# A change to a kernel

A Trainium2 kernel in Tile. Each change is traced through the code before it is run; then its result is given, and at the end why.

## The inputs

From the reference program:

~~~python
D_MODEL = 1024
BATCH = 1
SEQ = 1024
DEPTH = 2
ROPE_THETA = 10000.0
QBLOCK = 128
NORM_EPS = 1e-6
NEG_INF = -1e30
MLA_HEADS = 8
MLA_Q_LORA = 384
MLA_KV_LORA = 256
MLA_NOPE = 64
MLA_ROPE = 32
MLA_V = 64
SWA_HEADS = 8
SWA_KV_HEADS = 2
SWA_HD = 64
SWA_WINDOW = 128
DIFF_HEADS = 4
DIFF_HD = 64
FOX_HEADS = 8
FOX_HD = 64
FORGET_BIAS_MEAN = 3.0
EVEN_WIDTH = MLA_HEADS * MLA_V + SWA_HEADS * SWA_HD
ODD_WIDTH = DIFF_HEADS * 2 * DIFF_HD + FOX_HEADS * FOX_HD
EVEN_SPLITS = [MLA_Q_LORA, MLA_KV_LORA, MLA_ROPE, SWA_HEADS * SWA_HD,
               SWA_KV_HEADS * SWA_HD, SWA_KV_HEADS * SWA_HD, EVEN_WIDTH]
ODD_SPLITS = [DIFF_HEADS * 2 * DIFF_HD, DIFF_HEADS * 2 * DIFF_HD, DIFF_HEADS * 2 * DIFF_HD,
              FOX_HEADS * FOX_HD, FOX_HEADS * FOX_HD, FOX_HEADS * FOX_HD, FOX_HEADS, ODD_WIDTH]
EVEN_IN = sum(EVEN_SPLITS)
ODD_IN = sum(ODD_SPLITS)
kernel_name = 'hybrid_mla_swa_diff_fox_block'
_drawn_inputs = setup_inputs
def setup_inputs(seed: int = 0) -> dict:
    key = jax.random.key(seed)
    ks = jax.random.split(key, 20)
    n_even = (DEPTH + 1) // 2
    n_odd = DEPTH // 2
    def nrm(k, shape, std):
        return std * jax.random.normal(k, shape, jnp.float32)
    return {
        'x': nrm(ks[0], (BATCH, SEQ, D_MODEL), 1.0),
        'c': nrm(ks[1], (BATCH, D_MODEL), 1.0),
        'w_ada': nrm(ks[2], (DEPTH, D_MODEL, 3 * D_MODEL), 0.5 * D_MODEL ** -0.5),
        'b_ada': nrm(ks[3], (DEPTH, 3 * D_MODEL), 0.01),
        'g_pre': 1.0 + nrm(ks[4], (DEPTH, D_MODEL), 0.02),
        'g_post': 1.0 + nrm(ks[5], (DEPTH, D_MODEL), 0.02),
        'ev_w_in': nrm(ks[6], (n_even, D_MODEL, EVEN_IN), D_MODEL ** -0.5),
        'ev_q_norm': 1.0 + nrm(ks[7], (n_even, MLA_Q_LORA), 0.02),
        'ev_kv_norm': 1.0 + nrm(ks[8], (n_even, MLA_KV_LORA), 0.02),
        'ev_w_uq': nrm(ks[9], (n_even, MLA_Q_LORA, MLA_HEADS * (MLA_NOPE + MLA_ROPE)), MLA_Q_LORA ** -0.5),
        'ev_w_ukv': nrm(ks[10], (n_even, MLA_KV_LORA, MLA_HEADS * (MLA_NOPE + MLA_V)), MLA_KV_LORA ** -0.5),
        'ev_sinks': nrm(ks[11], (n_even, SWA_HEADS), 0.5),
        'ev_w_out': nrm(ks[12], (n_even, EVEN_WIDTH, D_MODEL), EVEN_WIDTH ** -0.5),
        'od_w_in': nrm(ks[13], (n_odd, D_MODEL, ODD_IN), D_MODEL ** -0.5),
        'od_forget_bias': FORGET_BIAS_MEAN + nrm(ks[14], (n_odd, FOX_HEADS), 0.5),
        'od_lambda': nrm(ks[15], (n_odd, 4, DIFF_HD), 0.1),
        'od_subln': 1.0 + nrm(ks[16], (n_odd, 2 * DIFF_HD), 0.02),
        'od_w_out': nrm(ks[17], (n_odd, ODD_WIDTH, D_MODEL), ODD_WIDTH ** -0.5),
    }
def setup_inputs(seed=0):
    import zlib
    import numpy as np
    out = dict(_drawn_inputs(seed))
    spreads = {}
    factors = {'b_ada': 3.006,
     'g_pre': 5.278,
     'g_post': 6.526,
     'ev_q_norm': 8.0,
     'ev_kv_norm': 8.0,
     'ev_sinks': 8.0,
     'od_subln': 8.0}
    for name, (base, spread) in spreads.items():
        noise = np.random.default_rng([zlib.crc32(name.encode()), seed]).standard_normal(out[name].shape)
        drawn = base * np.exp(spread * noise) if base else spread * noise
        out[name] = __import__('jax').numpy.asarray(drawn.astype(out[name].dtype))
    for name, factor in factors.items():
        out[name] = (out[name] * factor).astype(out[name].dtype)
    return out
~~~

## The kernel

This version passes the check below. Parts that the changes do not touch are left out, as marked.

~~~python
import math
from contextlib import ExitStack
import numpy as np
import concourse.bass as bass
import concourse.tile as tile
from concourse import mybir
from concourse._compat import with_exitstack
F32 = mybir.dt.float32
F32R = mybir.dt.float32r
BF16 = mybir.dt.bfloat16
AF = mybir.ActivationFunctionType
ALU = mybir.AluOpType
# ... lines 13 to 15 left out
BIG = 3.0e38
EPS = 1e-6
C = 512
LAM_INIT = 0.8 - 0.6 * math.exp(-0.3 * 1)
# ... lines 20 to 26 stand in the diff
        self.sb = ctx.enter_context(tc.tile_pool(name="sb", bufs=1))
        self.ps = ctx.enter_context(tc.tile_pool(name="ps", bufs=1, space=PSUM))
        self.dr = ctx.enter_context(tc.tile_pool(name="dr", bufs=1, space=DRAM))
        self.sb2 = None
# ... lines 31 to 33 left out
        self.ogd = d("ogd", [2, 8, 2, 128, C])
        self.gd = d("gd", [8, 2, 128, C])
        self.qd = d("qd", [4, 128, 1024])
        self.qrd = d("qrd", [2, 128, 1024])
        self.kd = d("kd", [4, 128, 1024])
        self.krd = d("krd", [32, 1024])
# ... lines 40 to 45 stand in the diff
        return pool.tile(shape, dt, name=f"{tag}_{self.n}", tag=tag, bufs=bufs or self.BUFS[tag])
    def tmp(self):
        return self.t("t", [128, C])
    def hl(self, tag):
        return self.t(tag, [128, C], F32R), self.t(tag, [128, C], F32R)
    def const(self, name, shape, dt=F32):
        return self.sb.tile(shape, dt, name=name, tag=name, bufs=1)
    PS = dict(S=2, pt=1, pj=2, o=1)
# ... lines 54 to 61 stand in the diff
        (lo_eng or nc.vector).tensor_tensor(out=lo, in0=src, in1=hi.bitcast(F32), op=ALU.subtract)
    def weight(self, ap, nk, m=128):
        nc = self.nc
        raw = self.t("wr", [128, 8, 128])
        hi = self.t("wh", [128, 8, 128], F32R)
        lo = self.t("wl", [128, 8, 128], F32R)
# ... lines 68 to 78 stand in the diff
                nxt = load(jobs[n + 1])
            for k0, nk, src, use in parts:
                both = self.psum("S") if dense else None
                for i, ch in enumerate(src):
                    p = both[:m, i * C:i * C + C] if dense else self.psum("pj")[:m]
                    for kc in range(nk):
                        sh, sl = src[ch][kc]
                        k = k0 + kc
                        nc.tensor.matmul(p, wh[:, k, :m], sh, start=(kc == 0), stop=False)
# ... lines 88 to 94 stand in the diff
        for x in tiles:
            s = self.tmp()
            nc.scalar.activation(s, x, AF.Square)
            if a is None:
                a = s
# ... lines 100 to 110 stand in the diff
        nc.scalar.activation(r, r, AF.Exp, scale=-0.5)
        nc.vector.tensor_tensor(out=w, in0=v, in1=r, op=ALU.mult)
        nc.vector.tensor_tensor(out=w, in0=w, in1=r, op=ALU.mult)
        nc.vector.tensor_scalar(w, w, -0.5, 1.5, op0=ALU.mult, op1=ALU.add)
        nc.vector.tensor_tensor(out=r, in0=r, in1=w, op=ALU.mult)
        return r
    def setup(self):
        nc, I = self.nc, self.I
# ... lines 119 to 126 left out
        nc.scalar.activation(th, self.v_c, AF.Tanh, scale=0.5)
# ... lines 128 to 131 left out
    def setup2(self):
        nc, I = self.nc, self.I
# ... lines 134 to 137 left out
        self.mask = self.const("mask", [128, 1024], BF16)
        nc.vector.memset(self.mask[:, :896], 0.0)
        nc.vector.tensor_copy(self.mask[:, 896:], tri[:, 128:256])
        self.smask = self.const("smask", [128, 256], BF16)
# ... lines 142 to 144 left out
        self.nsink = self.const("nsink", [128, 8])
# ... lines 146 to 148 left out
        l2 = self.t("sm8", [128, 8], bufs=1, pool=self.sb)
        for i in range(2):
# ... lines 151 to 153 left out
            nc.vector.tensor_reduce(out=l2[:, i:i + 1], in_=pr, axis=mybir.AxisListType.X, op=ALU.add)
        nc.scalar.activation(l2[:, 0:2], l2[:, 0:2], AF.Exp)
        self.nlam = self.const("nlam", [128, 1])
# ... lines 157 to 163 stand in the diff
        nc.sync.dma_start(self.rs, I["rs"])
    def ada(self, l, lo, hi, acc, raw):
        nc = self.nc
        n = (hi - lo) * 128
        a = acc()[:, :n]
        for kc in range(8):
# ... lines 170 to 182 left out
        for e in range(lo, hi, 4):
            m = self.mod[l][:, e:e + 4]
            if e // 8 == 1:
                nc.vector.scalar_tensor_tensor(out=m, in0=m, scalar=1.0, in1=self.v_gpre[:, l * 8 + e - 8:l * 8 + e - 4],
# ... lines 187 to 193 stand in the diff
            yield from self.ada(l, lo, lo + 4, slot, slot)
    def pre_norm(self, l, xs, r):
        nc = self.nc
        h = []
        for kc, x in enumerate(xs):
# ... lines 199 to 206 left out
    def rope(self, p, ch):
        nc = self.nc
        cs = slice(ch * C, ch * C + C)
# ... lines 210 to 217 left out
        return z
    def gate(self, p, dst):
        nc = self.nc
# ... lines 221 to 235 stand in the diff
        return pt
    def v_split(self, src, ch, V, heads, eng):
        nc = self.nc
        src = src.rearrange("p (b h d) -> p b h d", b=4, h=heads)
        hi = V[:, ch * 4:ch * 4 + 4, :, 0, :]
# ... lines 241 to 249 stand in the diff
        k0, k1 = keys
        o = 0
        while k0 < k1:
# ... lines 253 to 256 left out
            dst = S[:, o:o + w]
# ... lines 258 to 262 left out
            k0 = e
# ... lines 264 to 266 left out
    def soft(self, S, n, add, scale, init=BIG):
        nc = self.nc
        nm, l = self.small(), self.small()
        nc.vector.tensor_tensor_reduce(out=S[:, :n], in0=S[:, :n], in1=add, scale=-scale, scalar=init,
                                       op0=ALU.add, op1=ALU.min, accum_out=nm)
        P = self.t("p", [128, 1024])
        nc.scalar.activation(P[:, :n], S[:, :n], AF.Exp, bias=nm, scale=-1.0, accum_out=l)
        return P, l, nm
    def normalise(self, P, l, n):
        nc = self.nc
        r = self.small()
        nc.vector.reciprocal(r, l)
        nc.vector.tensor_scalar(P[:, :n], P[:, :n], r, None, op0=ALU.mult)
    def turn(self, blocks):
        nc = self.nc
        pt = self.psum("pt")
        for n, b in enumerate(blocks):
            nc.tensor.transpose(pt[:, n * 128:n * 128 + 128], b, self.ident)
        w = 128 * len(blocks)
        hi, lo = self.t("pt_h", [128, C], F32R), self.t("pt_l", [128, C], F32R)
        self.split(hi[:, :w], lo[:, :w], pt[:, :w])
        return hi, lo
    def pv64(self, o, V, h, kb, hi, lo, cols, qcols, start, stop):
        nc = self.nc
        w = V[:, kb, h].rearrange("p a d -> p (a d)")
        nc.tensor.matmul(o[:, qcols], w, hi[:, cols], start=start, stop=False)
        nc.tensor.matmul(o[:, qcols], w, lo[:, cols], start=False, stop=stop)
    def pv128(self, o, V, h, kb, hi, lo, cols, qcols, start, stop):
        nc = self.nc
# ... lines 296 to 353 stand in the diff
            z = self.tmp()
            self.nc.sync.dma_start(z, self.vd[n, ch])
            self.v_split(z, ch, V, 2, self.nc.gpsimd)
# ... lines 357 to 387 stand in the diff
        def qrope(w):
# ... lines 389 to 395 stand in the diff
                    t0, t1 = self.tmp(), self.tmp()
                    nc.vector.tensor_tensor(out=t0, in0=za, in1=ms[:, cs], op=ALU.mult)
                    nc.gpsimd.tensor_tensor(out=t1, in0=zb, in1=ms[:, cs], op=ALU.mult)
                    nc.vector.tensor_tensor(out=za, in0=za, in1=mc[:, cs], op=ALU.mult)
                    nc.gpsimd.tensor_tensor(out=zb, in0=zb, in1=mc[:, cs], op=ALU.mult)
                    nc.vector.tensor_tensor(out=za, in0=za, in1=t1, op=ALU.subtract)
                    nc.vector.tensor_tensor(out=zb, in0=zb, in1=t0, op=ALU.add)
# ... lines 403 to 425 stand in the diff
            g = self.tmp()
# ... lines 427 to 488 stand in the diff
        diff = u < 4
        heads = 1 if diff else 2
# ... lines 491 to 494 left out
        def qk(name):
            def use(ch, p):
                hi, lo = self.hl("qk")
                tiles(name)[ch] = (hi, lo)
                self.split(hi, lo, self.rope(p, ch) if diff else p)
            return use
# ... lines 501 to 507 stand in the diff
            tiles("g")[ch] = t
        e = u % 4
# ... lines 510 to 550 stand in the diff
        state = {}
        def use(ch, p):
            z, a, f = self.tmp()[:8], self.tmp()[:8], self.tmp()[:8]
# ... lines 554 to 560 left out
            nc.vector.tensor_tensor_scan(f, a, z, 0.0 if ch == 0 else last, op0=ALU.mult, op1=ALU.add)
            if ch == 0:
                nc.vector.tensor_copy(last, f[:, C - 1:C])
# ... lines 564 to 587 stand in the diff
        for u in range(8):
            raw = self.tmp()
# ... lines 590 to 593 left out
        acc = self.t("qk", [128, C])
        def use(_, p):
            y = self.t("qk", [128, C])
# ... lines 597 to 603 stand in the diff
        yield from self.project([(self.I["wout"][l, ft], 8, 128, [(0, 8, {ch: src}, use)]) for ft in range(8)], dense)
        self.acc = acc
# ... lines 606 to 614 left out
    @staticmethod
    def drain(g):
# ... lines 617 to 641 stand in the diff
        for c in a:
            yield c
            n += 1
            if n % every == 0:
                next(b, None)
    def run(self):
        nc, I = self.nc, self.I
# ... lines 649 to 651 left out
        with self.tc.tile_pool(name="early", bufs=1) as early:
            rs, xs = [], []
# ... lines 654 to 660 left out
            raw = lambda: self.t("raw", [128, 2048], bufs=5, pool=early)
            acc = lambda: self.t("acc", [128, 2048], bufs=1, pool=early)
            load_x(0)
            self.drain(self.ada(0, 0, 16, acc, raw))
# ... lines 665 to 667 left out
            rs.append(self.rstd(self.square_sum(xs[1], nc.gpsimd), 1024))
            h.append(self.pre_norm(0, xs[1], rs[1]))
# ... lines 670 to 677 stand in the diff
                dst[ch] = (hi, lo)
# ... lines 679 to 713 stand in the diff
        to_odd(1)
        units = [self.odd_unit(u, h) for u in range(8)]
        units[3][0].append(lambda chs: self.forget_sums(h))
# ... lines 717 to 731 stand in the diff
        self.drain(second)
        self.residual(1, ys[1], self.x1d, self.out)
# ... lines 734 to 755 left out
    fb = np.zeros((128, 1), f)
# ... lines 757 to 786 left out
    out["rs"] = np.tile(np.concatenate([-s.T, s.T]), (2, 1)).astype(f)
    c, s = _rope(32)
    out["mc"] = np.tile(c.T, (8, 1)).astype(f)
    out["ms"] = np.tile(s.T, (8, 1)).astype(f)
    out["mk"] = np.tile(np.concatenate([-s.T, s.T]), (4, 1)).astype(f)
# ... lines 792 to 811 left out
~~~

## The check

Each version is built for the chip and then run in the instruction-level simulator with its race detector on. The run must end, and the outputs must be finite and agree with the reference within bounds. A version can fail by a data race, a semaphore race, a deadlock, NaN or inf, wrong values, a read of memory that it has not written, or a refusal by the build. The simulator fills memory that was never written with NaN and refuses most reads of bytes that still belong to an earlier tile. Tile gives a tile its slot at its first write; tiles of one tag take their slots in the order in which the code first writes them, while other ready work may be reordered; a deadlock over slots is found when the kernel is built. The race detector takes semaphore waits and drains, with what follows from them, as order. Queue order serves between TensorE's matmuls and transposes, except in the row-tile case below; on another engine it does not order a compute instruction's write after an earlier compute instruction's read, whatever the distance. It also counts as data races, when nothing orders them, two engines on one PSUM bank and 32-partition quadrant, reads included; two matmuls from different row tiles of one tiling mode into one bank and quadrant; and two Pool instructions in which different Q7 cores both read or both write the same 16 partitions, the cores being counted from each operand's start partition. A wait on an engine's compute instruction covers its earlier compute instructions. Most reads of SBUF or PSUM bytes last written under another tensor's name are refused, padding included.

## Change 1, to the kernel above

~~~diff
--- before.py
+++ after.py
@@ -20,7 +20,7 @@
 SC64 = 64 ** -0.5
 SC96 = 96 ** -0.5
 class Trunk:
-    BUFS = dict(h=32, wr=2, wh=2, wl=2, qk=24, ad=2, v=2, p=3, pt_h=2, pt_l=2, g=4, t=6, x8=3, sm=24, oe=1)
+    BUFS = dict(h=32, wr=2, wh=2, wl=2, qk=20, ad=2, v=2, p=5, pt_h=2, pt_l=2, g=4, t=8, x8=2, sm=24)
     def __init__(self, ctx, tc, I, out):
         self.tc, self.nc, self.I, self.out = tc, tc.nc, I, out
         self.ctx = ctx
@@ -40,6 +40,7 @@
         self.vd = d("vd", [5, 2, 128, C])
         self.fd = d("fd", [8, 1024])
     EARLY = ("h", "wr", "wh", "wl", "t", "x8", "sm", "ad")
+    PE = mybir.EngineType.PE
     def t(self, tag, shape, dt=F32, bufs=None, pool=None):
         self.n += 1
         pool = pool or (self.sb if tag in self.EARLY else self.sb2)
@@ -54,8 +55,8 @@
     def psum(self, tag):
         self.n += 1
         return self.ps.tile([128, 1024 if tag == "S" else C], F32, name=f"{tag}_{self.n}", tag=tag, bufs=self.PS[tag])
-    def small(self):
-        return self.t("sm", [128, 1])
+    def small(self, n=1):
+        return self.t("sm", [128, 4])[:, :n]
     def split(self, hi, lo, src, lo_eng=None):
         nc = self.nc
         nc.scalar.activation(hi, src, AF.Copy)
@@ -68,11 +69,12 @@
         nc.sync.dma_start(raw[:, :nk, :m], ap)
         self.split(hi[:, :nk, :m], lo[:, :nk, :m], raw[:, :nk, :m], nc.gpsimd)
         return hi, lo
-    def project(self, jobs, dense=False):
+    def project(self, jobs, dense=False, mark=None):
         nc = self.nc
         jobs = list(jobs)
         load = lambda j: self.weight(j[0], j[1], j[2])
         nxt = load(jobs[0])
+        late = []
         for n, (_, _, m, parts) in enumerate(jobs):
             wh, wl = nxt
             if n + 1 < len(jobs):
@@ -88,7 +90,15 @@
                         nc.tensor.matmul(p, wh[:, k, :m], sl, start=False, stop=False)
                         nc.tensor.matmul(p, wl[:, k, :m], sh, start=False, stop=(kc == nk - 1))
                         yield 0.65
-                    use(ch, p)
+                        if kc == 1 and late:
+                            late.pop(0)()
+                    f = use(ch, p)
+                    if f:
+                        late.append(f)
+            if mark and mark(n):
+                yield mark(n)
+        for f in late:
+            f()
     def square_sum(self, tiles, eng):
         nc = self.nc
         a = None
@@ -100,11 +110,12 @@
             else:
                 eng.tensor_tensor(out=a, in0=a, in1=s, op=ALU.add)
         return a
-    def rstd(self, sq, n):
-        nc = self.nc
-        p = self.psum("pj")
+    def rstd(self, sq, n, r=None):
+        nc = self.nc
+        p = self.psum("pt")
         nc.tensor.matmul(p, self.ones, sq, start=True, stop=True)
-        v, r = self.tmp(), self.tmp()
+        v = self.tmp()
+        r = self.tmp() if r is None else r
         w = sq
         nc.vector.tensor_scalar(v, p, 1.0 / n, EPS, op0=ALU.mult, op1=ALU.add)
         nc.scalar.activation(r, v, AF.Ln)
@@ -157,7 +168,7 @@
         nc.vector.scalar_tensor_tensor(out=self.nlam, in0=l2[:, 1:2], scalar=-LAM_INIT, in1=l2[:, 0:1],
                                        op0=ALU.add, op1=ALU.subtract)
         self.subl = self.const("subl", [128, 1])
-        nc.vector.tensor_scalar(self.subl, self.v_subln, 0.5 * (1.0 - LAM_INIT), None, op0=ALU.mult)
+        nc.vector.tensor_scalar(self.subl, self.v_subln, 1.0 - LAM_INIT, None, op0=ALU.mult)
         self.rc = self.const("rc", [128, 1024])
         self.rs = self.const("rs", [128, 1024])
         nc.sync.dma_start(self.rc, I["rc"])
@@ -187,7 +198,7 @@
                                                op0=ALU.add, op1=ALU.mult)
             elif e // 8 == 2:
                 g = self.v_gpost[:, l * 8 + e - 16:l * 8 + e - 12]
-                nc.vector.tensor_tensor(out=m, in0=m, in1=g, op=ALU.mult)
+                nc.vector.scalar_tensor_tensor(out=m, in0=m, scalar=0.5, in1=g, op0=ALU.mult, op1=ALU.mult)
     def ada_behind(self):
         slot = lambda: self.t("ad", [128, C])
         for l, lo in [(0, 16), (0, 20)] + [(1, 4 * i) for i in range(6)]:
@@ -221,15 +232,16 @@
         th = self.tmp()
         nc.scalar.activation(th, p, AF.Tanh, scale=0.5)
         nc.vector.scalar_tensor_tensor(out=dst, in0=th, scalar=1.0, in1=p, op0=ALU.add, op1=ALU.mult)
-    def spill(self, src, *dsts):
+    def spill(self, src, dst):
         z = self.tmp()
         self.nc.scalar.activation(z, src, AF.Copy)
-        for rows, d in dsts:
-            self.nc.sync.dma_start(d, z[rows])
-    def turned(self, p):
-        nc = self.nc
+        self.nc.sync.dma_start(dst, z)
+    def copied(self, p):
         z = self.tmp()
-        nc.scalar.activation(z, p, AF.Copy)
+        self.nc.scalar.activation(z, p, AF.Copy)
+        return z
+    def turn_tokens(self, z):
+        nc = self.nc
         pt = self.psum("pt")
         for i in range(4):
             nc.tensor.transpose(pt[:, i * 128:i * 128 + 128], z[:, i * 128:i * 128 + 128], self.ident)
@@ -241,9 +253,9 @@
         lo = V[:, ch * 4:ch * 4 + 4, :, 1, :]
         for h in range(heads):
             self.split(hi[:, :, h], lo[:, :, h], src[:, :, h], eng)
-    def scores(self, qs, ks, i, keys, causal=False):
-        nc = self.nc
-        S = self.psum("S")
+    def scores(self, qs, ks, i, keys, causal=False, S=None):
+        nc = self.nc
+        S = self.psum("S") if S is None else S
         qh, ql = qs[i // 4]
         b = (i % 4) * 128
         qh, ql = qh[:, b:b + 128], ql[:, b:b + 128]
@@ -296,58 +308,100 @@
         nc.tensor.matmul(o[:, qcols], V[:, kb, 0, 0], hi[:, cols], start=start, stop=False)
         nc.tensor.matmul(o[:, qcols], V[:, kb, 0, 0], lo[:, cols], start=False, stop=False)
         nc.tensor.matmul(o[:, qcols], V[:, kb, 0, 1], hi[:, cols], start=False, stop=stop)
-    def causal_pair(self, j, Ps, o, pv, V, h):
-        for g in range(j + 1):
-            k0, k1 = 2 * g, 2 * g + 1
-            blk = lambda i, k: Ps[i][:, k * 128:k * 128 + 128]
-            last = g == j
-            bl = [blk(0, k0), blk(1, k0)] + ([] if last else [blk(0, k1)]) + [blk(1, k1)]
-            hi, lo = self.turn(bl)
-            pv(o, V, h, k0, hi, lo, slice(0, 256), slice(0, 256), g == 0, False)
-            if last:
-                pv(o, V, h, k1, hi, lo, slice(256, 384), slice(128, 256), False, True)
-            else:
-                pv(o, V, h, k1, hi, lo, slice(256, 512), slice(0, 256), False, False)
-            yield 0.9
-    def finish64(self, o, g, dst):
-        nc = self.nc
-        t = self.t("oe", [128, 256])
-        for h in range(2):
-            r = slice(64 * h, 64 * h + 64)
-            q = slice(64 - 64 * h, 128 - 64 * h)
-            nc.scalar.activation(t[r], o[q, h * 256:h * 256 + 256], AF.Copy)
-            nc.vector.tensor_tensor(out=t[r], in0=o[r, h * 256:h * 256 + 256], in1=t[r], op=ALU.add)
-        nc.vector.scalar_tensor_tensor(out=dst, in0=t, scalar=0.5, in1=g, op0=ALU.mult, op1=ALU.mult)
-    def attend64(self, l, u, chunks, gates, one_head):
-        nc = self.nc
-        for c in chunks:
-            if c and len(chunks) > 1:
-                yield "half"
-            og = self.tmp()
-            g = gates(c)
-            for jj in range(2):
-                j = 2 * c + jj
-                o = self.psum("o")
-                for h in range(2):
-                    yield from one_head(h, j, o[:, h * 256:h * 256 + 256])
-                self.finish64(o, g[:, jj * 256:jj * 256 + 256], og[:, jj * 256:jj * 256 + 256])
-            nc.sync.dma_start(self.ogd[l, u, c], og)
-    def softmax_pair(self, j, scale, scores, add):
-        Ps = []
-        for i in (2 * j, 2 * j + 1):
-            n = 128 * (i + 1)
-            S = scores(i)
-            P, l, _ = self.soft(S, n, add(n), scale)
-            self.normalise(P, l, n)
-            Ps.append(P)
-            yield 0.162 * (i + 1)
-        return Ps
-    def load_gate(self, n):
-        def get(c):
-            g = self.t("g", [128, C])
-            self.nc.sync.dma_start(g, self.gd[n, c])
-            return g
-        return get
+    def causal_groups(self, j, Ps, o, pv, cost, V, h):
+        def group(g):
+            k0, k1, last = 2 * g, 2 * g + 1, g == j
+            n = 3 if last else 4
+            def turn():
+                blk = lambda i, k: Ps[i][:, k * 128:k * 128 + 128]
+                return self.turn([blk(0, k0), blk(1, k0)] + ([] if last else [blk(0, k1)]) + [blk(1, k1)])
+            def acc(hl):
+                hi, lo = hl
+                pv(o(), V(), h, k0, hi, lo, slice(0, 256), slice(0, 256), g == 0, False)
+                if last:
+                    pv(o(), V(), h, k1, hi, lo, slice(256, 384), slice(128, 256), False, True)
+                else:
+                    pv(o(), V(), h, k1, hi, lo, slice(256, 512), slice(0, 256), False, False)
+            return turn, 0.109 * n, acc, cost * n
+        return [group(g) for g in range(j + 1)]
+    def finish64(self, o, h, g, dst):
+        nc = self.nc
+        t = self.tmp()
+        r = slice(64 * h, 64 * h + 64)
+        q = slice(64 - 64 * h, 128 - 64 * h)
+        nc.scalar.activation(t[r], o[q], AF.Copy)
+        nc.vector.tensor_tensor(out=t[r], in0=o[r], in1=t[r], op=ALU.add)
+        nc.gpsimd.tensor_tensor(out=t[r], in0=t[r], in1=g[r], op=ALU.mult)
+        nc.sync.dma_start(dst[r], t[r])
+    def causal_items(self, c, h, scores, add, scale, V, done):
+        o = []
+        for j in (2 * c, 2 * c + 1):
+            Ps = {}
+            def s_op(i, e, Ps=Ps):
+                n = 128 * (i + 1)
+                P, l, _ = self.soft(scores(i), n, add(n), scale)
+                self.normalise(P, l, n)
+                Ps[e] = P
+            def get(jj=j % 2):
+                if not o:
+                    o.append(self.psum("o"))
+                return o[0][:, jj * 256:jj * 256 + 256]
+            yield ([(lambda i=i, e=e, f=s_op: f(i, e), 0.162 * (i + 1)) for e, i in enumerate((2 * j, 2 * j + 1))],
+                   self.causal_groups(j, Ps, get, self.pv64, 0.109, V, h),
+                   (lambda: done(o[0])) if j % 2 else None)
+    def pipe(self, items):
+        late = []
+        prev = None
+        items = iter(items)
+        def fetch():
+            for x in items:
+                if isinstance(x[0], str):
+                    yield x
+                else:
+                    return x
+            return None
+        cur = yield from fetch()
+        for f, c in cur[0]:
+            f()
+            yield c
+        while cur is not None:
+            nxt = yield from fetch()
+            ss = list(nxt[0]) if nxt else []
+            n = len(ss)
+            G = cur[1]
+            for gi, (turn, tc_, acc, ac) in enumerate(G):
+                st = turn()
+                yield tc_
+                while late:
+                    f = late.pop(0)()
+                    if f:
+                        late.append(f)
+                        break
+                while ss and n - len(ss) < n * (gi + 1) / len(G):
+                    f, c = ss.pop(0)
+                    f()
+                    yield c
+                if prev:
+                    yield from prev()
+                def prev(acc=acc, st=st, ac=ac, end=cur[2] if gi == len(G) - 1 else None):
+                    acc(st)
+                    if end:
+                        f = end()
+                        if isinstance(f, tuple):
+                            yield f
+                        elif f:
+                            late.append(f)
+                    yield ac
+            cur = nxt
+        yield from prev()
+        while late:
+            f = late.pop(0)()
+            if f:
+                late.append(f)
+    def load_gate(self, n, c):
+        g = self.t("g", [128, C])
+        self.nc.sync.dma_start(g, self.gd[n, c])
+        return g
     def load_v(self, n):
         V = self.t("v", [128, 8, 2, 2, 64], F32R)
         for ch in range(2):
@@ -357,31 +411,33 @@
         return V
     def even_first(self, h):
         nc, I = self.nc, self.I
-        mc, ms, mk = (self.t("x8", [128, 1024]) for _ in range(3))
+        mc, ms = (self.t("x8", [128, 1024]) for _ in range(2))
         nc.sync.dma_start(mc, I["mc"])
         nc.sync.dma_start(ms, I["ms"])
-        nc.sync.dma_start(mk, I["mk"])
-        zc, zk = [[], []], [[], []]
         cn, kn = [[], []], [[], []]
-        def keep(zs, n, g, dst):
+        sq, rq, rk = {}, {}, {}
+        def keep(i, n, g, dst, rs):
             def use(ch, p):
-                z = self.t("qk", [128, C])
-                nc.scalar.activation(z, p, AF.Copy)
-                zs[ch].append(z)
-                if len(zs[ch]) == n:
-                    r = self.rstd(self.square_sum(zs[ch], nc.vector), 128 * n)
-                    for i, z in enumerate(zs[ch]):
-                        nc.vector.scalar_tensor_tensor(out=z, in0=z, scalar=g[:, i:i + 1], in1=r,
-                                                       op0=ALU.mult, op1=ALU.mult)
-                        hi, lo = self.hl("qk")
-                        self.split(hi, lo, z, nc.gpsimd)
-                        dst[ch].append((hi, lo))
+                hi, lo = self.hl("qk")
+                dst[ch].append((hi, lo))
+                s = self.t("g", [128, C]) if i == 0 else self.tmp()
+                nc.scalar.activation(s, p, AF.Square)
+                nc.scalar.activation(hi, p, AF.Copy, scale=g[:, i:i + 1])
+                nc.vector.scalar_tensor_tensor(out=lo, in0=p, scalar=g[:, i:i + 1], in1=hi.bitcast(F32),
+                                               op0=ALU.mult, op1=ALU.subtract)
+                if i == 0:
+                    sq[ch] = s
+                else:
+                    nc.gpsimd.tensor_tensor(out=sq[ch], in0=sq[ch], in1=s, op=ALU.add)
+                if i == n - 1:
+                    rs[ch] = self.rstd(sq[ch], 128 * n, self.t("p", [128, 1024])[:, :C])
             return use
         def kr(ch, p):
             cs = slice(ch * C, ch * C + C)
-            a, b = self.tmp(), self.tmp()
+            a, b, mk = self.tmp(), self.tmp(), self.tmp()
+            nc.sync.dma_start(mk, I["mk"][:, cs])
             nc.vector.tensor_tensor(out=a[64:96], in0=p[64:96], in1=mc[64:96, cs], op=ALU.mult)
-            nc.vector.tensor_tensor(out=b[64:96], in0=p[96:128], in1=mk[96:128, cs], op=ALU.mult)
+            nc.vector.tensor_tensor(out=b[64:96], in0=p[96:128], in1=mk[96:128], op=ALU.mult)
             nc.vector.tensor_tensor(out=a[64:96], in0=a[64:96], in1=b[64:96], op=ALU.add)
             nc.sync.dma_start(self.krd[:, cs], a[64:96])
         half = {}
@@ -389,7 +445,7 @@
             def use(ch, p):
                 cs = slice(ch * C, ch * C + C)
                 t = self.tmp()
-                nc.scalar.activation(t, p, AF.Copy)
+                nc.vector.tensor_tensor(out=t, in0=p, in1=rq[ch], op=ALU.mult)
                 half[w, ch] = t
                 if w == 1:
                     za, zb = half[0, ch], t
@@ -403,23 +459,29 @@
                     nc.sync.dma_start(self.qrd[0, :, cs], za)
                     nc.sync.dma_start(self.qrd[1, :, cs], zb)
             return use
-        def to(d):
-            return lambda ch, p: self.spill(p, (slice(0, 128), d[:, ch * C:ch * C + C]))
+        def to(d, r):
+            def use(ch, p):
+                z = self.tmp()
+                nc.vector.tensor_tensor(out=z, in0=p, in1=r[ch], op=ALU.mult)
+                nc.sync.dma_start(d[:, ch * C:ch * C + C], z)
+            return use
         def v(n):
             def use(ch, p):
-                self.spill(self.turned(p), (slice(0, 128), self.vd[n, ch]))
+                z = self.tmp()
+                nc.vector.tensor_tensor(out=z, in0=p, in1=rk[ch], op=ALU.mult)
+                return lambda: self.spill(self.turn_tokens(z), self.vd[n, ch])
             return use
         w, wl = I["wev"], I["wl"]
         hh = {0: h[0], 1: h[1]}
         full = lambda n, use: (w[n], 8, 128, [(0, 8, hh, use)])
-        jobs = [full(10 + i, keep(zc, 3, self.v_qn, cn)) for i in range(3)]
-        jobs += [full(13 + i, keep(zk, 2, self.v_kvn, kn)) for i in range(2)]
+        jobs = [full(10 + i, keep(i, 3, self.v_qn, cn, rq)) for i in range(3)]
+        jobs += [full(13 + i, keep(i, 2, self.v_kvn, kn, rk)) for i in range(2)]
         jobs += [full(15, kr)]
         jobs += [self.gate_job(h, 16 + u, u) for u in range(2)]
         cc, kk = {0: cn[0], 1: cn[1]}, {0: kn[0], 1: kn[1]}
         jobs += [(I["wqr"], 6, 128, [(3 * i, 3, cc, qrope(i)) for i in range(2)])]
         for u in range(4):
-            jobs += [(wl[u], 7, 128, [(0, 3, cc, to(self.qd[u])), (3, 2, kk, to(self.kd[u])), (5, 2, kk, v(u))])]
+            jobs += [(wl[u], 7, 128, [(0, 3, cc, to(self.qd[u], rq)), (3, 2, kk, to(self.kd[u], rk)), (5, 2, kk, v(u))])]
         return jobs
     def gate_job(self, h, wn, n):
         def use(ch, p):
@@ -427,62 +489,94 @@
             self.gate(p, g)
             self.nc.sync.dma_start(self.gd[n, ch], g)
         return (self.I["wev"][wn], 8, 128, [(0, 8, {0: h[0], 1: h[1]}, use)])
-    def latent_unit(self, u):
-        nc = self.nc
-        qs, ks = [], []
-        for hh in range(2):
-            hd = 2 * u + hh
-            for dst, parts in ((qs, [(0, 64, self.qd[u, 64 * hh:64 * hh + 64])] +
-                                [(64 + 16 * e, 80 + 16 * e, self.qrd[e, 16 * hd:16 * hd + 16]) for e in range(2)]),
-                               (ks, [(0, 64, self.kd[u, 64 * hh:64 * hh + 64]), (64, 96, self.krd[:, :])])):
-                raw = self.t("x8", [128, 1024])
-                for a, b, d in parts:
-                    nc.sync.dma_start(raw[a:b], d)
-                both = []
-                for ch in range(2):
-                    hi, lo = self.hl("qk")
-                    self.split(hi[:96], lo[:96], raw[:96, ch * C:ch * C + C], nc.gpsimd)
-                    both.append((hi[:96], lo[:96]))
-                dst.append(both)
-        V = self.load_v(u)
-        yield 0
-        def head(hh, j, o):
-            Ps = yield from self.softmax_pair(j, SC96, lambda i: self.scores(qs[hh], ks[hh], i, (0, i + 1)),
-                                              lambda n: self.mask[:, 1024 - n:])
-            yield from self.causal_pair(j, Ps, o, self.pv64, V, hh)
-        yield from self.attend64(0, u, range(2), self.load_gate(u), head)
-    def window_unit(self, u, c, qs, ks, V):
-        nc = self.nc
-        def head(hh, j, o):
-            r = slice(64 * hh, 64 * hh + 64)
+    def load_latent(self, u, hh):
+        nc = self.nc
+        hd = 2 * u + hh
+        out = []
+        for parts in ([(0, 64, self.qd[u, 64 * hh:64 * hh + 64])] +
+                      [(64 + 16 * e, 80 + 16 * e, self.qrd[e, 16 * hd:16 * hd + 16]) for e in range(2)],
+                      [(0, 64, self.kd[u, 64 * hh:64 * hh + 64]), (64, 96, self.krd[:, :])]):
+            raw = self.t("x8", [128, 1024])
+            for a, b, d in parts:
+                nc.sync.dma_start(raw[a:b], d)
+            both = []
+            for ch in range(2):
+                hi, lo = self.hl("qk")
+                self.split(hi[:96], lo[:96], raw[:96, ch * C:ch * C + C], nc.gpsimd)
+                both.append((hi[:96], lo[:96]))
+            out.append(both)
+        return out
+    def latent_items(self):
+        nxt = self.load_latent(0, 0)
+        Vn = self.load_v(0)
+        for hd in range(8):
+            u, hh = divmod(hd, 2)
+            qs, ks = nxt
+            if hh == 0:
+                V = Vn
+                g = [self.load_gate(u, c) for c in range(2)]
+            for c in range(2):
+                if c and hd < 7:
+                    nxt = self.load_latent(*divmod(hd + 1, 2))
+                    if hh:
+                        Vn = self.load_v(u + 1)
+                yield from self.causal_items(c, hh, lambda i, q=qs, k=ks: self.scores(q, k, i, (0, i + 1)),
+                                             lambda n: self.mask[:, 1024 - n:], SC96, lambda V=V: V,
+                                             lambda o, u=u, c=c, hh=hh, g=g: self.finish64(o, hh, g[c], self.ogd[0, u, c]))
+    def window_items(self, c, qw, ks, V):
+        for u in range(4):
+            yield ("need", f"qw{u}")
+            g = self.load_gate(4 + u, c)
+            for hh in range(2):
+                yield self.window_item(u, c, hh, qw[u], ks, V, g)
+    def window_item(self, u, c, hh, qs, ks, V, g):
+        nc = self.nc
+        r = slice(64 * hh, 64 * hh + 64)
+        hd = u + 4 * hh
+        sink, nsink = self.v_sinks[:, hd:hd + 1], self.nsink[:, hd:hd + 1]
+        st = {}
+        def s_op():
             q_ = {c: tuple(a[r] for a in qs[c])}
             k_ = [(a[r], b[r]) for a, b in ks]
-            hd = u + 4 * hh
-            sink = self.v_sinks[:, hd:hd + 1]
-            Ps = []
-            for i in (2 * j, 2 * j + 1):
-                keys = (max(i - 1, 0), i + 1)
-                n = 128 * (keys[1] - keys[0])
-                S = self.scores(q_, k_, i, keys)
-                P, l, nm = self.soft(S, n, self.smask[:, 256 - n:], SC64, init=self.nsink[:, hd:hd + 1])
-                e = self.small()
-                nc.scalar.activation(e, nm, AF.Exp, bias=sink)
-                nc.vector.tensor_tensor(out=l, in0=l, in1=e, op=ALU.add)
-                self.normalise(P, l, n)
-                Ps.append(P)
-                yield 0.35
-            b = lambda P, c: P[:, c * 128:c * 128 + 128]
-            if j == 0:
-                bl = [b(Ps[0], 0), b(Ps[1], 0), b(Ps[1], 1)]
-            else:
-                bl = [b(Ps[0], 1), b(Ps[1], 0), b(Ps[1], 1), b(Ps[0], 0)]
-            hi, lo = self.turn(bl)
-            self.pv64(o, V, hh, 2 * j, hi, lo, slice(0, 256), slice(0, 256), True, False)
-            if j:
-                self.pv64(o, V, hh, 2 * j - 1, hi, lo, slice(384, 512), slice(0, 128), False, False)
-            self.pv64(o, V, hh, 2 * j + 1, hi, lo, slice(256, 384), slice(128, 256), False, True)
-            yield 0.9
-        yield from self.attend64(0, 4 + u, [c], self.load_gate(4 + u), head)
+            S = self.psum("S")
+            P = self.t("p", [128, 1024])
+            nm, l = self.small(4), self.small(4)
+            for n in range(4):
+                i = 4 * c + n
+                a = 256 * n + (0 if i else 128)
+                s = S[:, a:256 * n + 256]
+                w = 256 * n + 256 - a
+                self.scores(q_, k_, i, (max(i - 1, 0), i + 1), S=s)
+                nc.vector.tensor_tensor_reduce(out=s, in0=s, in1=self.smask[:, 256 - w:], scale=-SC64, scalar=nsink,
+                                               op0=ALU.add, op1=ALU.min, accum_out=nm[:, n:n + 1])
+                nc.scalar.activation(P[:, a:a + w], s, AF.Exp, bias=nm[:, n:n + 1], scale=-1.0, accum_out=l[:, n:n + 1])
+            e, rr = self.small(4), self.small(4)
+            nc.scalar.activation(e, nm, AF.Exp, bias=sink)
+            nc.vector.tensor_tensor(out=l, in0=l, in1=e, op=ALU.add)
+            nc.vector.reciprocal(rr, l)
+            for n in range(4):
+                a = 256 * n + (0 if c or n else 128)
+                nc.vector.tensor_scalar(P[:, a:256 * n + 256], P[:, a:256 * n + 256], rr[:, n:n + 1], None, op0=ALU.mult)
+            st["P"] = P
+        def group(jj):
+            j = 2 * c + jj
+            def turn():
+                b = lambda n: st["P"][:, (4 * jj + n) * 128:(4 * jj + n) * 128 + 128]
+                return self.turn([b(1), b(2), b(3)] + ([b(0)] if j else []))
+            def acc(hl):
+                hi, lo = hl
+                if jj == 0:
+                    st["o"] = self.psum("o")
+                o = st["o"][:, jj * 256:jj * 256 + 256]
+                self.pv64(o, V, hh, 2 * j, hi, lo, slice(0, 256), slice(0, 256), True, False)
+                if j:
+                    self.pv64(o, V, hh, 2 * j - 1, hi, lo, slice(384, 512), slice(0, 128), False, False)
+                self.pv64(o, V, hh, 2 * j + 1, hi, lo, slice(256, 384), slice(128, 256), False, True)
+            return turn, 0.436, acc, 0.436
+        def done():
+            self.finish64(st["o"], hh, g, self.ogd[0, 4 + u, c])
+            return ("mark", "window0") if (u, hh, c) == (3, 1, 0) else None
+        return [(s_op, 1.3)], [group(0), group(1)], done
     def odd_unit(self, u, h):
         nc, I = self.nc, self.I
         st = {}
@@ -501,7 +595,8 @@
         def v(ch, p):
             if ch == 0:
                 st["V"] = self.t("v", [128, 8, heads, 2, 128 // heads], F32R)
-            self.v_split(self.turned(p), ch, st["V"], heads, nc.vector)
+            z, V = self.copied(p), st["V"]
+            return lambda: self.v_split(self.turn_tokens(z), ch, V, heads, nc.vector)
         def g(ch, p):
             t = self.t("g", [128, C])
             self.gate(p, t)
@@ -510,41 +605,48 @@
         first = (0, 4, 8, 24) if diff else (12, 16, 20, 28)
         jobs = [lambda chs, f=f, use=use: (I["wod"][f + e], 8, 128, [(0, 8, {c: h[c] for c in chs}, use)])
                 for f, use in zip(first, (qk("q"), qk("k"), v, g))]
-        return jobs, (self.diff_attention if diff else self.forget_attention)(u, st)
-    def diff_attention(self, u, st):
+        return jobs, lambda: (self.diff_items if diff else self.forget_items)(u, st)
+    def diff_items(self, u, st):
         nc = self.nc
         for c in range(2):
-            qs, ks, V, g = st["q"], st["k"], st["V"], st["g"]
-            if c:
-                yield "half"
-            o = self.psum("o")
-            for jj in range(2):
-                j = 2 * c + jj
-                Ps = []
-                for i in (2 * j, 2 * j + 1):
+            o = []
+            for j in (2 * c, 2 * c + 1):
+                Ps, maps = {}, {}
+                def s_op(e, i, m, Ps=Ps, maps=maps):
                     n = 128 * (i + 1)
-                    two_maps = []
-                    for m in range(2):
-                        r = slice(64 * m, 64 * m + 64)
-                        S = self.scores([(a[r], b[r]) for a, b in qs], [(a[r], b[r]) for a, b in ks], i, (0, i + 1))
-                        two_maps.append(self.soft(S, n, self.mask[:, 1024 - n:], SC64))
-                        yield 0.162 * (i + 1)
-                    (P1, l1, _), (P2, l2, _) = two_maps
-                    r1, r2 = self.small(), self.small()
-                    nc.vector.reciprocal(r1, l1)
-                    nc.vector.reciprocal(r2, l2)
-                    nc.vector.tensor_tensor(out=r2, in0=r2, in1=self.nlam, op=ALU.mult)
-                    nc.vector.tensor_scalar(P2[:, :n], P2[:, :n], r2, None, op0=ALU.mult)
-                    nc.vector.scalar_tensor_tensor(out=P1[:, :n], in0=P1[:, :n], scalar=r1, in1=P2[:, :n],
-                                                   op0=ALU.mult, op1=ALU.add)
-                    Ps.append(P1)
-                yield from self.causal_pair(j, Ps, o[:, jj * 256:jj * 256 + 256], self.pv128, V, 0)
-            z = self.tmp()
-            nc.scalar.activation(z, o, AF.Copy)
-            r = self.rstd(self.square_sum([z], None), 128)
-            nc.vector.scalar_tensor_tensor(out=z, in0=z, scalar=self.subl, in1=r, op0=ALU.mult, op1=ALU.mult)
-            nc.gpsimd.tensor_tensor(out=z, in0=z, in1=g[c], op=ALU.mult)
-            nc.sync.dma_start(self.ogd[1, u, c], z)
+                    r = slice(64 * m, 64 * m + 64)
+                    S = self.scores([(a[r], b[r]) for a, b in st["q"][:i // 4 + 1]],
+                                    [(a[r], b[r]) for a, b in st["k"][:i // 4 + 1]], i, (0, i + 1))
+                    P, l, _ = self.soft(S, n, self.mask[:, 1024 - n:], SC64)
+                    ri = self.small()
+                    nc.vector.reciprocal(ri[:, :1], l)
+                    if m == 0:
+                        maps[e] = P, ri
+                    else:
+                        P1, r1 = maps[e]
+                        nc.vector.tensor_tensor(out=ri[:, :1], in0=ri[:, :1], in1=self.nlam, op=ALU.mult)
+                        nc.vector.tensor_scalar(P[:, :n], P[:, :n], ri[:, :1], None, op0=ALU.mult)
+                        nc.vector.scalar_tensor_tensor(out=P1[:, :n], in0=P1[:, :n], scalar=r1[:, :1], in1=P[:, :n],
+                                                       op0=ALU.mult, op1=ALU.add)
+                        Ps[e] = P1
+                def get(jj=j % 2, o=o):
+                    if not o:
+                        o.append(self.psum("o"))
+                    return o[0][:, jj * 256:jj * 256 + 256]
+                def done(c=c, o=o):
+                    z, s = self.tmp(), self.tmp()
+                    nc.scalar.activation(z, o[0], AF.Copy)
+                    nc.scalar.activation(s, z, AF.Square)
+                    def later():
+                        r = self.rstd(s, 128)
+                        nc.vector.scalar_tensor_tensor(out=z, in0=z, scalar=self.subl, in1=r, op0=ALU.mult, op1=ALU.mult)
+                        nc.gpsimd.tensor_tensor(out=z, in0=z, in1=st["g"][c], op=ALU.mult)
+                        nc.sync.dma_start(self.ogd[1, u, c], z)
+                    return later
+                yield ([(lambda e=e, i=i, m=m, f=s_op: f(e, i, m), 0.162 * (i + 1))
+                        for e, i in enumerate((2 * j, 2 * j + 1)) for m in range(2)],
+                       self.causal_groups(j, Ps, get, self.pv128, 0.162, lambda: st["V"], 0),
+                       done if j % 2 else None)
     def forget_sums(self, h):
         nc = self.nc
         last = self.const("flast", [8, 1])
@@ -564,24 +666,29 @@
             nc.vector.tensor_scalar(z, f, -8.0, None, op0=ALU.mult)
             nc.sync.dma_start(self.fd[:, ch * C:ch * C + C], z)
         return (self.I["wff"], 8, 8, [(0, 8, {0: h[0], 1: h[1]}, use)])
-    def forget_attention(self, u, st):
-        nc = self.nc
-        qs, ks, V, g = st["q"], st["k"], st["V"], st["g"]
+    def forget_items(self, u, st):
+        nc = self.nc
         fb = []
         for hh in range(2):
             t = self.t("x8", [128, 1024])
             hd = 2 * (u - 4) + hh
             nc.sync.dma_start(t, self.fd[hd:hd + 1, :].to_broadcast([128, 1024]))
             fb.append(t)
-        yield 0
-        def head(hh, j, o):
-            r = slice(64 * hh, 64 * hh + 64)
-            q_ = [(a[r], b[r]) for a, b in qs]
-            k_ = [(a[r], b[r]) for a, b in ks]
-            Ps = yield from self.softmax_pair(j, SC64, lambda i: self.scores(q_, k_, i, (0, i + 1), causal=True),
-                                              lambda n: fb[hh][:, :n])
-            yield from self.causal_pair(j, Ps, o, self.pv64, V, hh)
-        yield from self.attend64(1, u, range(2), lambda c: g[c], head)
+        for c in range(2):
+            for hh in range(2):
+                r = slice(64 * hh, 64 * hh + 64)
+                def scores(i, r=r):
+                    return self.scores([(a[r], b[r]) for a, b in st["q"][:i // 4 + 1]],
+                                       [(a[r], b[r]) for a, b in st["k"][:i // 4 + 1]], i, (0, i + 1), causal=True)
+                def done(o, c=c, hh=hh):
+                    self.finish64(o, hh, st["g"][c], self.ogd[1, u, c])
+                    return ("mark", "odd0") if (u, c, hh) == (7, 0, 1) else None
+                yield from self.causal_items(c, hh, scores, lambda n, f=fb[hh]: f[:, :n], SC64, lambda: st["V"], done)
+    def odd_items(self, units):
+        for u, (_, make) in enumerate(units):
+            yield ("need", f"u{u}")
+            yield from make()
+            yield ("mark", f"a{u}")
     def mix_out(self, l, ch, ys, dense):
         nc = self.nc
         src = []
@@ -597,7 +704,7 @@
             n = len(ys)
             nc.scalar.activation(y, p, AF.Copy, scale=self.mod[l][:, 16 + n:17 + n])
             s = self.tmp() if n else acc
-            nc.scalar.activation(s, p, AF.Square)
+            nc.scalar.activation(s, p, AF.Square, scale=0.5)
             if n:
                 nc.gpsimd.tensor_tensor(out=acc, in0=acc, in1=s, op=ALU.add)
             ys.append(y)
@@ -617,25 +724,24 @@
         for _ in g:
             pass
     @staticmethod
-    def until_half(g):
-        for c in g:
-            if c == "half":
-                return
-    @staticmethod
     def weave(main, total_main, fill, total_fill):
-        a = b = 0.0
-        fill = iter(fill)
-        for c in main:
-            if c == "half":
-                continue
-            a += c
-            while b < a / total_main * total_fill:
-                x = next(fill, None)
-                if x is None:
-                    break
-                b += x
-        for _ in fill:
-            pass
+        marks = set()
+        side = [[main, 0.0, total_main], [fill, 0.0, total_fill]]
+        def step(k):
+            x = next(side[k][0], None)
+            if x is None:
+                side[k][0] = None
+            elif isinstance(x, float):
+                side[k][1] += x
+            elif x[0] == "mark":
+                marks.add(x[1])
+            else:
+                while x[1] not in marks:
+                    assert side[1 - k][0] is not None, x
+                    step(1 - k)
+        while side[0][0] or side[1][0]:
+            live = [k for k in range(2) if side[k][0]]
+            step(min(live, key=lambda k: side[k][1] / side[k][2]))
     @staticmethod
     def both(a, b, every):
         n = 0
@@ -670,8 +776,10 @@
             self.setup2()
         self.sb2 = self.ctx.enter_context(self.tc.tile_pool(name="sb2", bufs=1))
         behind = self.ada_behind()
-        self.drain(self.both(self.project(self.even_first(h), dense=True), behind, 6))
+        self.drain(self.both(self.project(self.even_first(h), dense=True), behind, 2))
+        self.drain(behind)
         ks, qw = [None, None], [[None, None] for _ in range(4)]
+        ys = [[], []]
         def ropes(dst):
             def use(ch, p):
                 hi, lo = self.hl("qk")
@@ -679,35 +787,33 @@
                 self.split(hi, lo, self.rope(p, ch))
             return use
         def v(ch, p):
-            self.spill(self.turned(p), (slice(0, 128), self.vd[4, ch]))
+            z = self.copied(p)
+            return lambda: self.spill(self.turn_tokens(z), self.vd[4, ch])
         hh = {0: h[0], 1: h[1]}
         full = lambda n, use: (I["wev"][n], 8, 128, [(0, 8, hh, use)])
-        rest = [self.gate_job(h, 16 + u, u) for u in (2, 3)] + [self.gate_job(h, 6 + u, 4 + u) for u in range(4)]
-        rest += [full(1, v), full(0, ropes(ks))]
-        for u in range(4):
-            m = [rest[0:2], rest[2:4], rest[4:6], rest[6:8]][u]
-            self.weave(self.latent_unit(u), 24.0, self.both(self.project(m), behind, 3), 20.8)
-        self.drain(behind)
-        V = None
-        for u in range(4):
-            job = self.project([full(2 + u, ropes(qw[u]))])
-            if u == 0:
-                self.drain(job)
-                V = self.load_v(4)
-            else:
-                self.weave(self.window_unit(u - 1, 0, qw[u - 1], ks, V), 6.4, job, 10.4)
-        self.drain(self.window_unit(3, 0, qw[3], ks, V))
-        ys = [[], []]
-        def win1():
-            for u in range(4):
-                yield from self.window_unit(u, 1, qw[u], ks, V)
-        self.weave(win1(), 26.0, self.mix_out(0, 0, ys[0], False), 41.6)
+        def fill():
+            jobs = [self.gate_job(h, 16 + u, u) for u in (2, 3)] + [full(1, v)]
+            jobs += [self.gate_job(h, 6 + u, 4 + u) for u in range(4)]
+            yield from self.project(jobs)
+            yield ("need", "latent")
+            yield from self.project([full(0, ropes(ks))] + [full(2 + u, ropes(qw[u])) for u in range(4)],
+                                    mark=lambda n: ("mark", f"qw{n - 1}") if n else None)
+            yield ("need", "window0")
+            yield from self.mix_out(0, 0, ys[0], False)
+        def main():
+            yield from self.latent_items()
+            yield ("mark", "latent")
+            yield ("need", "qw0")
+            V = self.load_v(4)
+            for c in range(2):
+                yield from self.window_items(c, qw, ks, V)
+        with self.tc.manual_schedule(engines={self.PE}):
+            self.weave(self.pipe(main()), 150.0, fill(), 170.0)
         h = []
         def to_odd(ch):
             self.residual(ch, ys[ch], I["x"], self.x1d)
             h.append(self.pre_norm(1, ys[ch], self.rstd(self.square_sum(ys[ch], nc.vector), 1024)))
         second = self.mix_out(0, 1, ys[1], True)
-        acc = self.acc
         next(second)
         to_odd(0)
         self.drain(second)
@@ -717,15 +823,21 @@
         j0, j1 = units[0][0], units[1][0]
         self.drain(self.project([j([0]) for j in j0 + j1[:2]], dense=True))
         self.drain(self.project([j([1]) for j in j0], dense=True))
-        for u in range(7):
-            jobs = [j([0, 1]) for j in units[u + 1][0]]
-            if u == 0:
-                jobs = [j([0]) for j in j1[2:]] + [j([1]) for j in j1]
-            self.weave(units[u][1], 26.0, self.project(jobs), 41.6)
+        def fill_odd():
+            yield ("mark", "u0")
+            for u in range(1, 8):
+                if u > 1:
+                    yield ("need", f"a{u - 2}")
+                jobs = [j([0, 1]) for j in units[u][0]]
+                if u == 1:
+                    jobs = [j([0]) for j in j1[2:]] + [j([1]) for j in j1]
+                yield from self.project(jobs)
+                yield ("mark", f"u{u}")
+            yield ("need", "odd0")
+            yield from self.mix_out(1, 0, ys[0], False)
         ys = [[], []]
-        last = units[7][1]
-        self.until_half(last)
-        self.weave(last, 17.0, self.mix_out(1, 0, ys[0], False), 41.6)
+        with self.tc.manual_schedule(engines={self.PE}):
+            self.weave(self.pipe(self.odd_items(units)), 194.0, fill_odd(), 343.0)
         second = self.mix_out(1, 1, ys[1], True)
         next(second)
         self.residual(0, ys[0], self.x1d, self.out)
~~~

### Trace

1. The hunks in order.
 - `BUFS`: `qk` 24→20, `p` 3→5, `t` 6→8, `x8` 3→2, `oe` dropped. `PE` added. `small` becomes a [128,4] tile.
 - `project`: deferred closures `late`, marks. `rstd`: PSUM tag `pt` replaces `pj`, optional `r`.
 - `subl`, `ada`, the `Square` in `mix_out`: factor 0.5 moved.
 - `spill`, `copied`, `turn_tokens`: `turned` cut in two. `scores`: optional `S`.
 - `causal_groups`, `finish64`, `causal_items`, `pipe`, `load_gate`: new pipeline; `finish64` multiplies on Pool by halves of partitions.
 - `even_first`: norm factor applied after the projection. `latent_items`, `window_item`, `diff_items`, `forget_items`, `odd_items`: item generators.
 - `weave`: marks and needs; `manual_schedule` for PE.

2. Space. `p` adds 8 KiB, `qk` gives back 8 KiB, `t` adds 4 KiB, `x8` gives back 4 KiB, `oe` gives back 1 KiB; `sm` grows by at most 288 bytes. There is no growth overall. PSUM stays S 2×2 + pt 1 + pj 2 + o 1 = 8 banks.

3. Values. The gate is (tanh+1)·p, twice silu. `finish64` and `subl` lose 0.5, so `wout` products double; `y` is scaled by `mod`, which now carries 0.5, and the sum of squares uses `scale=0.5`. These agree. In `even_first`, `hi` is p·g and `lo` is p·g−hi; `to`, `qrope` and `v` multiply by `rq` or `rk`, which vary only along tokens, so the scaling commutes with the matmul. `kr` had no norm before either.

4. Slots in `even_first`. `cn` takes 3×2×2 = 12 `qk` tiles and `kn` 8: exactly 20. `rq` and `rk` take 4 of 5 `p`; `mc`, `ms` fill `x8`; `sq` takes 2 of 4 `g`. `qrope` peaks at 2 held halves plus `t`, `t0`, `t1` = 5 of 8.

5. Slots in the first weave. Two latent heads hold 16 `qk`. Later `ks` 4 + `qw` 16 = 20. In `mix_out(0, 0)`, `acc` and eight `y` want 9, while chunk 0 of `qw` frees 8. Is `y7` stuck? At mark `window0`, main stands near 134/150 and fill at 124.8/170. Fill ends at 166.4/170 = 0.979, by which main has emitted about 13 more units, hence the scores of u=0 and u=1 for chunk 1, freeing 8 more. It closes. The tag of `src` is in omitted lines; the old code held 4+8 `qk` beside `acc` and the `y` tiles, so 16 more would not have fitted in 24.

6. `p` in `diff_items`: current item 2, next item `P1`, `P1` and one transient `P2`: 5 of 5. The last `turn` of an item precedes the last `s_op`, so nothing exceeds 5. `pt_h`: pending `st` plus the new one, 2 of 2.

7. `V` in the odd weave, 2 slots. Mark `a{u-2}` comes from `fetch`, while the last item of u−2 still has about 5 units of groups to emit. `V(u)` is first written about 26 fill units after that need. For u=2: mark near m=16.7, fill 31.2; V0's last `acc` near m=24.5 (fill about 43), V2 near fill 57. For u=4: `need u4` near m=81 forces fill from 143 to 166; V4 is written inside, with V2 long released and V3 live. For u=7: V7 near 276, V5 released. No third tile is live.

8. Needs that call each other. Main yields `a{k-1}` before `need u{k}`, so fill, forced toward `u{k}`, finds `a{k-2}` already marked. `latent` precedes `need qw0`. `load_gate(2)` runs near main 0.33 of its total, where fill is past the 20.8 that writes `gd[2]` and `gd[3]`; `vd[4]` is written before `need latent`.

9. Window blocks. For c=0, n=0, `a`=128, so `P[:, 0:128]` is unwritten; `turn` for j=0 takes b(1), b(2), b(3) only. For j≥1, b(0) is written. `nm` has all four columns written before `activation(e, nm, ...)`. Each start matmul in a shared bank follows a completed region. PE writing region 1 while DVE or ACT works on region 0 of that bank is one tile, serialised by Tile's bank tracking. One item uses one head, so one row tile per S tile; reuse of a slot waits on the readers.

10. `finish64`. `nc.scalar.activation(t[r], o[q], AF.Copy)` and the DVE add are as before in form; the two SBUF/PSUM operands are legal. New is `nc.gpsimd.tensor_tensor(out=t[r], in0=t[r], in1=g[r], op=ALU.mult)`. The operands are in SBUF, so Pool may take them. For h=0, r is 0:64: cores 0 to 3 on partitions 0 to 63. For h=1, r is 64:128: by the check's counting, from the start partition, cores 0 to 3 read and write partitions 64 to 127. Which cores touch those partitions in neighbouring Pool instructions?

11. `weight` calls `self.split(..., nc.gpsimd)` on all 128 partitions from start 0, so cores 4 to 7 read and write partitions 64 to 127. `load_latent` splits `hi[:96]` from start 0: cores 4 and 5 on 64 to 95. Both are woven among the items with h=1. The Trainium skill's GPSIMD page states that consecutive Pool instructions are no barrier between cores, since each core starts the next one when its own share is done; where the later one reads partitions that a different core wrote in the preceding one, it asks for a wait on the producer's completion semaphore between them.

12. Is there such a wait by chance? The Pool multiply of h=1 is followed by `nc.sync.dma_start(dst[r], t[r])`, whose wait is on the SP queue. The next weight split waits for the DMA into `raw`, the ACT write of `hi` and the matmuls that freed `wl`; none depends on the multiply. In reverse, the multiply waits on the DVE add, which waits on `o` and ACT; a weight split for a future job is not in that chain. The bytes differ, so byte tracking alone gives Tile no reason to add a wait. The pair is left unordered, on many instances (latent, window and forget heads with hh=1).

13. Did the earlier code have this? The old `finish64` used ACT and DVE; its printed Pool operands start at partition 0. Whether the detector wants the same bytes as well as the same 16 partitions decides it: the rule as worded names partitions, and counts reads against reads, which fits a conflict of cores rather than of bytes.

14. Weighing. Slots, values, marks and space close. The exposed access is the Pool multiply at start partition 64 beside full-width Pool splits with no semaphore between. The forecast is a data race; the remaining doubt is the byte reading of the rule.

Verdict before the run: it fails with a data race (chance of passing: 36 in 100).

### Result

The version passed the check.

## Why change 1 passed

A near version was refused by the build:

~~~text
ValueError: Not enough space for pool "sb2" with 96 kb per partition, max_allocated=0 in MemoryType.SB. There was 93.5625 kb per partition left
  Pool allocated at kernel.py:777
  line 920, in kernel: trunk_kernel(tc, aps, out)
~~~

From that version to this one:

~~~diff
--- before.py
+++ after.py
@@ -21,5 +21,5 @@
 SC96 = 96 ** -0.5
 class Trunk:
-    BUFS = dict(h=32, wr=2, wh=2, wl=2, qk=20, ad=2, v=2, p=5, pt_h=2, pt_l=2, g=4, t=8, x8=2, sm=24, oe=2)
+    BUFS = dict(h=32, wr=2, wh=2, wl=2, qk=20, ad=2, v=2, p=5, pt_h=2, pt_l=2, g=4, t=8, x8=2, sm=24)
     def __init__(self, ctx, tc, I, out):
         self.tc, self.nc, self.I, self.out = tc, tc.nc, I, out
@@ -327,5 +327,5 @@
     def finish64(self, o, h, g, dst):
         nc = self.nc
-        t = self.t("oe", [128, C])
+        t = self.tmp()
         r = slice(64 * h, 64 * h + 64)
         q = slice(64 - 64 * h, 128 - 64 * h)
~~~

The tightest place is the space left for `sb2`. Its tags, per partition: `qk` 20 × 2 KiB = 40, `v` 2 × 8 = 16, `p` 5 × 4 = 20, `pt_h` 4, `pt_l` 4, `g` 8, in all 92 KiB. The near version also had `oe=2` with `self.t("oe", [128, C])`, two slots of 2 KiB, which makes exactly the 96 kb of the message. The message gives 93.5625 kb left; `sb` is the same in both versions, so the passing version fits with 1.5625 KiB to spare.

What keeps it is `t = self.tmp()` in `finish64` together with `BUFS` without `oe`: the scratch is taken from the eight `t` slots already counted in `sb`. The deciding rule, that a pool must fit in what earlier pools left, comes from the message.

The Pool multiply on `t[r]` with `r` = 64:128 was not reported. One direction is ordered in print: `nc.sync.dma_start(dst[r], t[r])` makes SP wait for the multiply, and a `raw` load that SP issues later, which the next weight split waits for, follows it. For a split traced before the multiply no such chain is printed in general. The check's rule names partitions, not bytes, so likely other waits cover it; the run does not show which.

On a chip. No chip run of this version is shown, and a pass in the simulator leaves that open.

The trace in hindsight. Step 12 went wrong: "none depends on the multiply". It named the SP wait and the DMA into `raw`, but did not join them: `weight` issues `nc.sync.dma_start(raw[:, :nk, :m], ap)` on the same SP. When that load is issued after the `ogd` store, the split is ordered after the multiply. So the claim of "many instances" unordered in both directions was too wide.

Step 13 left open whether shared partitions without shared bytes count, then step 14 forecast on the harsher reading without one pair shown unordered from end to end.

Step 2 was right that nothing grows (`sm` by at most 288 bytes, `oe` gives back 1 KiB), but it formed no total for `sb2`. The shapes in print give 92 KiB, which would have shown how little room a separate `oe` had. The unit counts of step 5 (124.8, 166.4, about 134) and the five `p` tiles of step 6 recount correctly. Step 5's "freeing 8 more" is wrong: `dst[ch] = (hi, lo)` gives two tiles per unit and chunk, so chunk 1 of u=0 and u=1 frees four, which still covers the one that `y7` lacks.

To carry over. When a rewrite gives a helper a wider scratch tile, add up the pool's tags in bytes and see which pool pays for it. Before calling two Pool instructions unordered, follow the waits through the queue that stores one's result and loads the other's input.
